# A change to a kernel

A Trainium2 kernel in Tile for eight cores. Each change is traced through the code before it is run; then its result is given, and at the end why.

## The reference

~~~python
import math
import jax, jax.numpy as jnp
from jax import lax
import numpy as np
D_MODEL = 1024
BATCH = 1
SEQ = 1024
DEPTH = 1
CHUNK = 64
HEAD_DIM = 64
POOL_WINDOWS = (2, 4, 8, 16)
POOL_WIDTH = D_MODEL // 4
POOL_GROUP = POOL_WIDTH // len(POOL_WINDOWS)
DSA_WIDTH = 3 * D_MODEL // 8
DSA_HEADS = DSA_WIDTH // HEAD_DIM
FOX_WIDTH = 3 * D_MODEL // 8
FOX_HEADS = FOX_WIDTH // HEAD_DIM
MIX_WIDTH = POOL_WIDTH + DSA_WIDTH + FOX_WIDTH
IDX_HEADS = 8
IDX_DIM = 32
DSA_TOPK_MAX = 256
DSA_QBLOCK = 32
FOX_QBLOCK = 128
RMS_EPS = 1e-6
IN_SIZES = (
    POOL_WIDTH, POOL_WIDTH,
    DSA_WIDTH, DSA_WIDTH, DSA_WIDTH, DSA_WIDTH,
    IDX_HEADS * IDX_DIM, IDX_DIM, IDX_HEADS,
    FOX_WIDTH, FOX_WIDTH, FOX_WIDTH, FOX_WIDTH,
    FOX_HEADS,
)
IN_COLS = 2 * POOL_WIDTH + 4 * DSA_WIDTH + IDX_HEADS * IDX_DIM + IDX_DIM + IDX_HEADS + 4 * FOX_WIDTH + FOX_HEADS
kernel_name = 'hybrid_pool_dsa_fox_chunk_causal'
def rmsnorm(x, g):
    xf = x.astype(jnp.float32)
    y = xf * lax.rsqrt(jnp.mean(xf * xf, axis=-1, keepdims=True) + RMS_EPS)
    return (y * g.astype(jnp.float32)).astype(x.dtype)
def split_columns(z):
    parts = []
    off = 0
    for n in IN_SIZES:
        parts.append(z[..., off:off + n])
        off += n
    return parts
def pool_mixer(v, w_grp, scale):
    B, L, _ = v.shape
    vf = v.astype(jnp.float32)
    cs = jnp.pad(jnp.cumsum(vf, axis=1), ((0, 0), (1, 0), (0, 0)))
    t = jnp.arange(L)
    outs = []
    for gi, w in enumerate(POOL_WINDOWS):
        sl = slice(gi * POOL_GROUP, (gi + 1) * POOL_GROUP)
        c = cs[:, :, sl]
        lo = jnp.maximum(t + 1 - w, 0)
        win_sum = c[:, t + 1] - c[:, lo]
        cnt = (t + 1 - lo).astype(jnp.float32)[None, :, None]
        outs.append(win_sum / cnt - vf[:, :, sl])
    p = jnp.stack(outs, axis=2).astype(v.dtype)
    y = jnp.einsum('blgc,gcd->blgd', p, w_grp).reshape(B, L, POOL_WIDTH)
    return y * scale
def dsa_mixer(q, k, v, iq, ik, iw, topk):
    B, L, H, dh = q.shape
    n_blocks = L // DSA_QBLOCK
    key_pos = jnp.arange(L)
    sm_scale = 1.0 / math.sqrt(dh)
    gather = jax.vmap(lambda arr, idx: arr[idx])
    def block(bi):
        start = bi * DSA_QBLOCK
        qb = lax.dynamic_slice_in_dim(q, start, DSA_QBLOCK, axis=1)
        iqb = lax.dynamic_slice_in_dim(iq, start, DSA_QBLOCK, axis=1)
        iwb = lax.dynamic_slice_in_dim(iw, start, DSA_QBLOCK, axis=1)
        qpos = start + jnp.arange(DSA_QBLOCK)
        limit = (qpos // CHUNK + 1) * CHUNK
        dots = jnp.einsum('bqhd,bsd->bqhs', iqb, ik).astype(jnp.float32)
        score = jnp.einsum('bqh,bqhs->bqs', iwb.astype(jnp.float32), jax.nn.relu(dots))
        admissible = key_pos[None, None, :] < limit[None, :, None]
        score = jnp.where(admissible, score, -jnp.inf)
        _, sel = lax.top_k(score, topk)
        valid = sel < limit[None, :, None]
        kg = gather(k, sel)
        vg = gather(v, sel)
        s = jnp.einsum('bqhd,bqkhd->bqhk', qb, kg).astype(jnp.float32) * sm_scale
        s = jnp.where(valid[:, :, None, :], s, -jnp.inf)
        p = jax.nn.softmax(s, axis=-1).astype(v.dtype)
        return jnp.einsum('bqhk,bqkhd->bqhd', p, vg)
    o = lax.map(block, jnp.arange(n_blocks))
    return jnp.transpose(o, (1, 0, 2, 3, 4)).reshape(B, L, H, dh)
def fox_mixer(q, k, v, log_f):
    B, L, H, dh = q.shape
    sm_scale = 1.0 / math.sqrt(dh)
    F = jnp.transpose(jnp.cumsum(log_f, axis=1), (0, 2, 1))
    outs = []
    for bi in range(L // FOX_QBLOCK):
        s0 = bi * FOX_QBLOCK
        e = s0 + FOX_QBLOCK
        s = jnp.einsum('bqhd,bkhd->bhqk', q[:, s0:e], k[:, :e]).astype(jnp.float32) * sm_scale
        s = s + F[:, :, s0:e, None] - F[:, :, None, :e]
        mask = jnp.arange(s0, e)[:, None] >= jnp.arange(e)[None, :]
        s = jnp.where(mask[None, None], s, -jnp.inf)
        p = jax.nn.softmax(s, axis=-1).astype(v.dtype)
        outs.append(jnp.einsum('bhqk,bkhd->bqhd', p, v[:, :e]))
    return jnp.concatenate(outs, axis=1)
def setup_float32(seed: int = 0) -> dict:
    key = jax.random.key(0)
    ks = jax.random.split(key, 9)
    x = jax.random.normal(ks[0], (BATCH, SEQ, D_MODEL), jnp.float32)
    w_in = jax.random.normal(ks[1], (DEPTH, D_MODEL, IN_COLS), jnp.float32) * D_MODEL ** -0.5
    norm_g = 1.0 + 0.02 * jax.random.normal(ks[2], (DEPTH, D_MODEL), jnp.float32)
    pool_w = jax.random.normal(ks[3], (DEPTH, len(POOL_WINDOWS), POOL_GROUP, POOL_GROUP), jnp.float32) * POOL_GROUP ** -0.5
    pool_scale = 1.0 + 0.1 * jax.random.normal(ks[4], (DEPTH, POOL_WIDTH), jnp.float32)
    fox_bf = 3.0 + 0.5 * jax.random.normal(ks[5], (DEPTH, FOX_HEADS), jnp.float32)
    w_out = jax.random.normal(ks[6], (DEPTH, MIX_WIDTH, D_MODEL), jnp.float32) * MIX_WIDTH ** -0.5
    final_g = 1.0 + 0.02 * jax.random.normal(ks[7], (D_MODEL,), jnp.float32)
    return {'x': x, 'w_in': w_in, 'norm_g': norm_g, 'pool_w': pool_w, 'pool_scale': pool_scale,
            'fox_bf': fox_bf, 'w_out': w_out, 'final_g': final_g}
def reference_float32(x, w_in, norm_g, pool_w, pool_scale, fox_bf, w_out, final_g):
    B, L, _ = x.shape
    topk = min(DSA_TOPK_MAX, L // 4)
    idx_w_scale = IDX_HEADS ** -0.5
    for layer in range(DEPTH):
        h = rmsnorm(x, norm_g[layer])
        z = jnp.einsum('bld,dc->blc', h, w_in[layer])
        (pv, pg, dq, dk, dv, dg, iq, ik, iw, fq, fk, fv, fg, ff) = split_columns(z)
        a_out = pool_mixer(pv, pool_w[layer], pool_scale[layer]) * jax.nn.silu(pg)
        b_o = dsa_mixer(dq.reshape(B, L, DSA_HEADS, HEAD_DIM), dk.reshape(B, L, DSA_HEADS, HEAD_DIM),
                        dv.reshape(B, L, DSA_HEADS, HEAD_DIM), iq.reshape(B, L, IDX_HEADS, IDX_DIM),
                        ik, iw * idx_w_scale, topk)
        b_out = b_o.reshape(B, L, DSA_WIDTH) * jax.nn.silu(dg)
        log_f = jax.nn.log_sigmoid(ff.astype(jnp.float32) + fox_bf[layer].astype(jnp.float32))
        c_o = fox_mixer(fq.reshape(B, L, FOX_HEADS, HEAD_DIM), fk.reshape(B, L, FOX_HEADS, HEAD_DIM),
                        fv.reshape(B, L, FOX_HEADS, HEAD_DIM), log_f)
        c_out = c_o.reshape(B, L, FOX_WIDTH) * jax.nn.silu(fg)
        mixed = jnp.concatenate([a_out, b_out, c_out], axis=-1)
        x = x + jnp.einsum('blc,cd->bld', mixed, w_out[layer])
    return rmsnorm(x, final_g)
_drawn_inputs = setup_float32
def setup_float32(seed=0):
    import zlib
    import numpy as np
    out = dict(_drawn_inputs(seed))
    spreads = {}
    factors = {'norm_g': 5.933, 'fox_bf': 4.402, 'final_g': 2.861}
    for name, (base, spread) in spreads.items():
        noise = np.random.default_rng([zlib.crc32(name.encode()), seed]).standard_normal(out[name].shape)
        drawn = base * np.exp(spread * noise) if base else spread * noise
        out[name] = __import__('jax').numpy.asarray(drawn.astype(out[name].dtype))
    for name, factor in factors.items():
        out[name] = (out[name] * factor).astype(out[name].dtype)
    return out
def setup_inputs():
    return {k: jnp.asarray(v).astype(jnp.bfloat16) for k, v in setup_float32(0).items()}
def reference(**inputs):
    out = reference_float32(**{k: v.astype(jnp.float32) for k, v in inputs.items()})
    return jax.tree.map(lambda v: v.astype(jnp.bfloat16), out)
~~~

## The kernel

This version passes the check below. Parts that the changes do not touch are left out, as marked.

~~~python
import contextlib
import numpy as np
from concourse import mybir
import concourse.bass as bass
from concourse.libnrt import PhysicalAddress, get_dma_mask_from_physical, logical_to_physical_core_id
F32 = mybir.dt.float32
F16 = mybir.dt.float16
BF = mybir.dt.bfloat16
ALU = mybir.AluOpType
ACT = mybir.ActivationFunctionType
GROUPS = [list(range(8))]
NITER = 9
NEG = -30000.0
def input_shard_spec():
    return {}
def _consts():
    p = np.arange(128)
    g, i = p // 16, p % 16
    lim = np.zeros((8, 128, 8), np.float32)
    pool = np.zeros((8, 128, 8, 128), np.float16)
    for c in range(8):
# ... lines 22 to 24 left out
        lim[c, :, 0] = pos
        lim[c, :, 1] = n
        lim[c, :, 2] = 1024.0 / n2
# ... lines 28 to 32 left out
        lim[c, :, 3] = 1 - 1024.0 / n2
        lim[c, :, 2] = 1024.0 / n2 * (hi - lo) ** 2
        lim[c, :, 5] = -1024.0 / n2
        lim[c, :, 6] = -lo / (hi - lo)
        lim[c, :, 7] = np.where(n > 256, 3e38, -1e29)
        hpos = 128 * g + 16 * ((c + 7) % 8) + i
        for wi, wd in enumerate((2, 4, 8, 16)):
# ... lines 40 to 49 left out
    cst = np.zeros((128, 408), np.float32)
    q2 = np.arange(128)
    cst[:, 0:128] = np.eye(128)
    cst[:, 128:256] = (q2[:, None] % 16 == (np.arange(128) // 8)[None, :])
    cst[:, 256:384] = (q2[:, None] <= q2[None, :])
    cst[:, 384:392] = (q2[:, None] // 16 == np.arange(8)[None, :])
    cst[:, 392:408] = (q2[:, None] // 8 == np.arange(16)[None, :])
    return lim, pool, cst
def kernel(tc, ins, outs):
    nc = tc.nc
    x, w_in, norm_g, pool_w = ins["x"], ins["w_in"], ins["norm_g"], ins["pool_w"]
    pool_scale, fox_bf, w_out, final_g = ins["pool_scale"], ins["fox_bf"], ins["w_out"], ins["final_g"]
    out = outs[0]
    lim_t, pool_t, cst_t = _consts()
    lim_d = nc.inline_tensor(lim_t, name="limtab")
    pool_d = nc.inline_tensor(pool_t, name="pooltab")
# ... lines 66 to 71 stand in the diff
        sb = es.enter_context(tc.sbuf_pool(name="sb", bufs=1))
        wk = es.enter_context(tc.sbuf_pool(name="wk", bufs=2))
        ps = es.enter_context(tc.psum_pool(name="ps", bufs=2))
        es.enter_context(tc.manual_schedule())
        def T(shape, dt, name, tag=None):
            if tag:
                return sb.tile(shape, dt, name=name, tag=tag)
            return sb.tile(shape, dt, name=name)
        def big():
            return ps.tile([128, 1024], F32, name="big", tag="big", bufs=3)
        def small(shape=(128, 512), dt=F32):
            return ps.tile(list(shape), dt, name="small", tag="small", bufs=2)
        mm = nc.tensor.matmul
        dma = nc.sync.dma_start
        vec, act, pl = nc.vector, nc.scalar, nc.gpsimd
        def later(inst, after):
            tc.add_manual_dep(inst.ins, after.ins.name, mybir.DependencyInfo(mybir.DependencyClass.Sync, mybir.DependencyReason.DATA), reason="later")
        def bcast(dst, src, **kw):
            with tc.collective(replica_groups=GROUPS, shared_outs=[dst], sems=1) as cc:
                o = kw.pop("view", dst)
                cc.remote_dma_broadcast_einops(o, src, remote_sem=cc.sems[0], **kw)
                cc.wait_inc(cc.sems[0], 16, acquire=[dst])
        ROWS = dict(repeat="R (g i) f -> S (R i) g f", sizes=dict(i=16))
        HV = [slice(0, 4), slice(4, 8)]
        H2 = [slice(0, 512), slice(512, 1024)]
        cst = T([128, 408], BF, "cst")
# ... lines 98 to 103 stand in the diff
        widx = T([128, 8, 296], BF, "widx", tag="s_e")
        dma(out=widx[:], in_=wv[:, :, 2048:2344])
        wff = T([128, 8, 6], BF, "wff")
        dma(out=wff[:], in_=wv[:, :, 3880:3886])
        bfB = T([128, 6], BF, "bfB")
        dma(out=bfB[:], in_=fox_bf[0:1, :].broadcast_to([128, 6]))
        wk_ = [T([128, 8, 384], BF, "wk%d" % a, tag="t_wk%d" % a) for a in range(2)]
        wv_ = [T([128, 8, 384], BF, "wv%d" % a, tag="t_wv%d" % a) for a in range(2)]
        wq_ = [T([128, 8, 384], BF, "wq%d" % a, tag="t_wq%d" % a) for a in range(2)]
        wg_ = [T([128, 8, 384], BF, "wg%d" % a) for a in range(2)]
        wp = T([128, 8, 512], BF, "wp")
# ... lines 115 to 123 stand in the diff
        def const(v, name):
            t = T([128, 1], F32, name)
            vec.memset(t[:], v)
            return t
        tiny, one1, mhalf = const(1e-20, "tiny"), const(1.0, "one1"), const(-0.5, "mhalf")
        th = const(0.5, "th")
        wrm = T([128, 512], F16, "wrm")
        vec.memset(wrm[:], 0.0)
        L = T([128, 1152], F16, "L")
        key = T([128, 1024], F32, "key", tag="s_c")
        pl.iota(key[:], pattern=[[1, 1024]], base=0, channel_multiplier=0, allow_small_or_imprecise_dtypes=True)
        key8 = T([128, 8], F32, "key8")
        pl.tensor_copy(key8[:], key[:, 0:8])
        on32 = T([128, 128], F32, "on32")
        pl.memset(on32[:], 1.0)
        on16 = T([128, 128], F16, "on16")
        pl.memset(on16[:], 1.0)
        idb = cst[:, 0:128]
        idn = T([128, 128], F16, "idn")
        pl.tensor_copy(idn[:], idb)
        id32 = T([128, 128], F32, "id32")
        pl.tensor_copy(id32[:], idb)
        sel = T([128, 24], F32, "sel")
        pl.tensor_copy(sel[:], cst[:, 384:408])
        pl.memset(L[:].bitcast(F32), 0.0)
        vos = [T([128, 6, 65], F16, "vo%d" % a) for a in range(2)]
        for a in range(2):
            pl.memset(vos[a][:, :, 64:65], 1.0)
        psc_ = ps.tile([128, 1024], F32, name="score", tag="big", bufs=3)
        def warm(n):
            for _ in range(n):
                mm(psc_[:, 0:512], wrm[:, 0:128], wrm[:], start=True, stop=True)
        warm(9)
        junkA = T([128, 1024], BF, "junkA")
        def rstd(xt, name):
            ss = T([128, 1], F32, "ss" + name)
            act.activation(out=junkA[:], in_=xt, func=ACT.Square, scale=1.0 / 32, accum_out=ss[:])
            r = T([128, 1], F32, "r" + name)
# ... lines 162 to 171 stand in the diff
        warm(2)
        xg = T([128, 8, 128], F32, "xg", tag="s_f")
        hb = T([128, 8, 128], BF, "hb")
        lb = T([128, 8, 128], BF, "lb")
        for s in HV:
            vec.tensor_tensor(out=xg[:, s, :], in0=px[:, s, :], in1=gT[:, s, None].broadcast_to([128, 4, 128]), op=ALU.mult)
        ro = rstd(xo[:], "o")
        dg = T([128, 128], F32, "dg")
        pl.tensor_scalar(out=dg[:], in0=id32[:], scalar1=ro[:], scalar2=None, op0=ALU.mult)
        for s in HV:
            act.copy(hb[:, s, :], xg[:, s, :])
            vec.tensor_tensor(out=lb[:, s, :], in0=xg[:, s, :], in1=hb[:, s, :], op=ALU.subtract)
        pl.memset(Qa[0][64:67], -1.0)
        for a in range(2):
            pl.memset(Qa[a][64:65].bitcast(F32), 0.0)
        pi = big()
        for k in range(8):
            mm(pi[:, 0:296], hb[:, k, :], widx[:, k, :], start=(k == 0), stop=False)
        prb = small()
        mm(prb[:, 0:128], on32[:], dg[:], start=True, stop=True)
        for k in range(8):
            mm(pi[:, 0:296], lb[:, k, :], widx[:, k, :], start=False, stop=(k == 7))
        warm(3)
        rB = T([128, 128], F32, "rB")
        act.copy(rB[:], prb[:, 0:128])
        hT = T([128, 8, 128], F16, "hT")
        for s in HV:
            vec.tensor_tensor(out=hT[:, s, :], in0=xg[:, s, :], in1=rB[:, None, :].broadcast_to([128, 4, 128]), op=ALU.mult)
        zi = T([128, 296], F32, "zi")
        act.activation(out=zi[:, 256:296], in_=pi[:, 256:296], func=ACT.Copy, scale=ro[:])
        ziop = act.activation(out=zi[:, 0:256], in_=pi[:, 0:256], func=ACT.Copy, scale=ro[:])
        k3 = T([128, 96], F16, "k3")
        vec.tensor_copy(k3[:, 0:32], zi[:, 256:288])
        vec.tensor_tensor(out=k3[:, 32:64], in0=zi[:, 256:288], in1=k3[:, 0:32], op=ALU.subtract)
        vec.tensor_copy(k3[:, 64:96], zi[:, 256:288])
        pk = small([96, 128], F16)
        nc.tensor.transpose(pk[:], k3[:], idn[:])
        k3T = T([96, 128], F16, "k3T")
# ... lines 210 to 217 stand in the diff
        iqv = zi[:, 0:256].rearrange("p (h d) -> p h d", h=8)
        q3 = T([128, 8, 96], F16, "q3")
        act.copy(q3[:, :, 32:64], iqv)
        vec.tensor_copy(q3[:, :, 0:32], iqv)
        vec.tensor_tensor(out=q3[:, :, 64:96], in0=iqv, in1=q3[:, :, 0:32], op=ALU.subtract)
        A = T([128, 16, 8], F32, "A")
        pl.tensor_tensor(
            out=A[:], in0=cst[:, 128:256].rearrange("p (q h) -> p q h", h=8),
            in1=zi[:, None, 288:296].broadcast_to([128, 16, 8]), op=ALU.mult)
        u = T([128, 6], F32, "u")
        vec.tensor_tensor(out=u[:], in0=pff[:, 0:6], in1=bfB[:], op=ALU.add)
        ua = T([128, 6], F32, "ua")
        act.activation(out=ua[:], in_=u[:], func=ACT.Abs)
        act.activation(out=ua[:], in_=ua[:], func=ACT.Exp, scale=-1.0)
        act.activation(out=ua[:], in_=ua[:], func=ACT.Ln, bias=one1[:])
        lf = T([128, 6], F32, "lf")
        lfop = vec.scalar_tensor_tensor(out=lf[:], in0=u[:], scalar=0.0, in1=ua[:], op0=ALU.min, op1=ALU.subtract)
        lfg = T([128, 8, 6], F32, "lfg")
        bcast(lfg[:], lf[:], **ROWS)
        def proj_T(w3, pt, ts=range(3)):
            for t in ts:
                for k in range(8):
                    mm(pt[:, 128 * t:128 * t + 128], w3[:, k, 128 * t:128 * t + 128], hT[:, k, :], start=(k == 0), stop=(k == 7))
        def k_evac(a, pt):
            kT = T([64, 16, 6, 8], F16, "kT%d" % a)
            v = pt[:, 0:384].rearrange("p (t g i) -> p t g i", t=3, i=16)
            d = kT[:].rearrange("p i (t two) g -> p two t g i", two=2)
            act.copy(d[:, 0], v[0:64])
            op = act.copy(d[:, 1], v[64:128])
            bcast(Kg[a][0:64], kT[:].rearrange("p i h g -> p (i h g)"), view=Kg[a][0:64].rearrange("p (r i) h g -> p r (i h g)", r=8), repeat="R p f -> S p R f")
            return op
        def v_mm(a, pv):
            for k in range(8):
                mm(pv[:, 0:384], hT[:, k, :], wv_[a][:, k, :], start=(k == 0), stop=(k == 7))
        def v_evac(a, pv):
            op = act.copy(vos[a][:, :, 0:64], pv[:, 0:384].rearrange("p (h d) -> p h d", d=64))
            bcast(Vg[a][:], vos[a][:].rearrange("p h d -> p (h d)"), **ROWS)
            return op
        def q_evac(a, pt, on_act):
            v = pt[:, 0:384].rearrange("p (t q) -> p t q", q=128)
            d = Qa[a][0:64].rearrange("p (t two) q -> p two t q", two=2)
            for j in range(2):
                if on_act:
                    act.activation(out=d[:, j], in_=v[64 * j:64 * j + 64], func=ACT.Copy, scale=0.125)
                else:
                    vec.tensor_scalar(out=d[:, j], in0=v[64 * j:64 * j + 64], scalar1=0.125, scalar2=None, op0=ALU.mult)
        pkq = big()
        proj_T(wk_[0], pkq[:, 0:512], ts=[0, 1])
        pq = small([96, 8, 128], F16)
        for h in range(8):
            nc.tensor.transpose(pq[:, h, :], q3[:, h, :], idn[:])
        plw = small()
        mm(plw[:, 0:8], A[:].rearrange("p q h -> p (q h)"), sel[:, 0:8], start=True, stop=True)
        proj_T(wk_[0], pkq[:, 0:512], ts=[2])
        iqT = T([96, 128, 8], F16, "iqT", tag="t_iqT")
        act.copy(iqT[:, 64:128, :].rearrange("p q h -> p h q"), pq[:, :, 64:128])
        vec.tensor_copy(iqT[:, 0:64, :].rearrange("p q h -> p h q"), pq[:, :, 0:64])
        iwc = T([128, 8], F32, "iwc")
        vec.tensor_copy(iwc[:], plw[:, 0:8])
        vec.tensor_tensor(
# ... lines 278 to 287 stand in the diff
        l16 = T([128, 2, 48], F16, "l16")
        lgv = lfg[:].rearrange("p g h -> p (g h)")
        pl.tensor_copy(l16[:, 0], lgv)
        pl.tensor_tensor(out=l16[:, 1], in0=lgv, in1=l16[:, 0], op=ALU.subtract)
        maskC = T([128, 1024], F16, "maskC")
        Rs = {}
        pds = {}
        def dots(g):
            n = 128 * (g + 1)
            pd = big() if g >= 4 else small()
            for h0 in range(0, n, 512):
                m = min(512, n - h0)
                rhs = ikg[:].rearrange("p r (g i) -> p g r i", i=16)[:, h0 // 128:(h0 + m) // 128]
                mm(pd[:, h0:h0 + m], iqT[:, 16 * g:16 * g + 16, :].rearrange("p q h -> p (q h)"), rhs, start=True, stop=True)
            pds[g] = pd
        def relu(g):
# ... lines 304 to 308 left out
            if g % 2 == 1:
                act.activation(out=R[:, 0:n], in_=pds[g][:, 0:n], func=ACT.Relu)
# ... lines 311 to 313 left out
        def score(g):
            n = 128 * (g + 1)
            for h0 in range(0, n, 512):
                m = min(512, n - h0)
                mm(psc_[:, h0:h0 + m], L[:, 128 * g:128 * g + 128], Rs[g][:, h0:h0 + m], start=(g == 7), stop=(g == (0 if h0 == 0 else 4)))
        def dr(*gs):
            for g in gs:
# ... lines 321 to 359 stand in the diff
        vec.bn_aggr(out=mv[:], in_=bst[:])
        vec.scalar_tensor_tensor(out=m2[:], in0=mv[:, 0:1], scalar=lim[:, 3:4], in1=mv[:, 0:1], op0=ALU.mult, op1=ALU.mult)
        vec.scalar_tensor_tensor(out=va[:], in0=m2[:], scalar=mv[:, 1:2], in1=tiny[:], op0=ALU.add, op1=ALU.max)
        vec.tensor_scalar(out=va[:], in0=va[:], scalar1=lim[:, 2:3], scalar2=None, op0=ALU.mult)
        vec.tensor_scalar(out=nb[:], in0=mv[:, 0:1], scalar1=lim[:, 5:6], scalar2=None, op0=ALU.mult)
# ... lines 365 to 388 stand in the diff
        nm16 = T([128, 12], F16, "nm16")
        junkS = T([128, 1024], BF, "junkS")
        junk16 = T([128, 1024], F16, "junk16")
        def max_S(a, h, mask=None):
            pS = big()
            kk = 67 if a == 0 else 64
            for hf in range(2):
                rhs = Kg[a][0:kk, :, h, 4 * hf:4 * hf + 4].rearrange("p m g -> p g m")
                mm(pS[:, 512 * hf:512 * hf + 512], Qa[a][0:kk, h, :], rhs, start=True, stop=mask is None)
                if mask is not None:
                    mm(pS[:, 512 * hf:512 * hf + 512], idn[:], mask[:, 512 * hf:512 * hf + 512], start=False, stop=True)
            return pS
        S16s = {}
        def fox_S(h):
            pS = max_S(0, h, maskC)
            S16s[h] = wk.tile([128, 1024], F16, name="S16", tag="R", bufs=3)
            return act.copy(S16s[h][:], pS[:])
        def fox_max(h):
            vec.tensor_scalar(out=junk16[:], in0=S16s[h][:], scalar1=1.0, scalar2=-60000.0, op0=ALU.mult, op1=ALU.max, accum_out=mx[:, h:h + 1])
        def dsa_max(h, pS):
            vec.tensor_tensor_reduce(out=junkS[:], in0=pS[:], in1=maskD[:], op0=ALU.add, op1=ALU.max, scale=1.0, scalar=-1e30, accum_out=mx[:, 6 + h:7 + h])
            vec.tensor_scalar(out=nm16[:, 6 + h:7 + h], in0=mx[:, 6 + h:7 + h], scalar1=-1.0, scalar2=None, op0=ALU.mult)
        def negmax(a, h0, n, pm):
            j0 = 6 * a + h0
            for j in range(n):
                mm(pm[64:65, 128 * j:128 * j + 128], nm16[:, j0 + j:j0 + j + 1], idn[:], start=True, stop=True)
            act.copy(Qa[a][64:65, h0:h0 + n, :], pm[64:65, 0:128 * n].rearrange("p (h q) -> p h q", q=128))
        def att_S(a, h, mask, pS):
            kk = 67 if a == 0 else 65
            for kb in range(8):
# ... lines 419 to 421 left out
                mm(pS[:, o:o + w], Kg[a][0:kk, :, h, kb], Qa[a][0:kk, h, q0:128], start=True, stop=False)
                m1 = min(128, 16 * (kb + 1)) if a == 0 else 128
                mm(pS[:, o:o + m1 - q0], mask[:, 128 * kb:128 * kb + 128], idn[:, q0:m1], start=False, stop=True)
        cnt = [0]
        def att_E(pS):
            pt = PTs[cnt[0] % 3]
            cnt[0] += 1
            act.activation(out=pt[:, 0:4, :], in_=pS[:, 0:512].rearrange("p (k q) -> p k q", q=128), func=ACT.Exp)
            act.activation(out=pt[:, 4:8, 64:128], in_=pS[:, 512:768].rearrange("p (k q) -> p k q", q=64), func=ACT.Exp)
            return pt
        def att_V(a, h, pt, po):
            for kb in range(8):
                mm(po[:, 65 * h:65 * h + 65], pt[:, kb, :], Vg[a][:, kb, 65 * h:65 * h + 65], start=(kb == 0), stop=(kb == 7))
        def att_fin(po, c0):
            rv = T([128, 6], F32, "rv%d" % c0)
            pv = po[:, 0:390].rearrange("p (h e) -> p h e", e=65)
            vec.reciprocal(rv[:, :, None], pv[:, :, 64:65])
            o = T([128, 6, 64], F16, "o%d" % c0)
            vec.tensor_tensor(out=o[:], in0=pv[:, :, 0:64], in1=rv[:, :, None].broadcast_to([128, 6, 64]), op=ALU.mult)
            return o
        def gate(o, c0, eng):
            eng.tensor_tensor(out=mixed[:, c0:c0 + 384], in0=o[:].rearrange("p h d -> p (h d)"), in1=G[:, c0:c0 + 384], op=ALU.mult)
        def silu(pz, c0, n):
            gt = wk.tile([128, 768], F32, name="gt", tag="gt", bufs=1)
            gh = wk.tile([128, 768], F16, name="gh", tag="gh", bufs=1)
            act.activation(out=gh[:, 0:n], in_=pz, func=ACT.Copy, scale=0.5)
            act.activation(out=gt[:, 0:n], in_=pz, func=ACT.Tanh, scale=0.5)
            pl.tensor_tensor(out=gt[:, 0:n], in0=gt[:, 0:n], in1=gh[:, 0:n], op=ALU.mult)
            pl.tensor_tensor(out=G[:, c0:c0 + n], in0=gt[:, 0:n], in1=gh[:, 0:n], op=ALU.add)
        def gates():
            pgz = big()
            for (o0, n0, wt) in ((0, 384, lambda k: wg_[0][:, k, :]), (384, 128, lambda k: wg_[1][:, k, 0:128]), (512, 256, lambda k: wg_[1][:, k, 128:384])):
                for k in range(8):
                    mm(pgz[:, o0:o0 + n0], hT[:, k, :], wt(k), start=(k == 0), stop=(k == 7))
            silu(pgz[:, 0:768], 256, 768)
        def pool_1():
            ppv = small()
            for k in range(8):
                mm(ppv[:], hT[:, k, :], wp[:, k, :], start=(k == 0), stop=(k == 7))
            pvs = T([128, 256], F16, "pvs")
            pvop = act.copy(pvs[:], ppv[:, 0:256])
            pvg = T([128, 8, 256], F16, "pvg")
            bcast(pvg[:], pvs[:], repeat="R p f -> S p R f")
            silu(ppv[:, 256:512], 0, 256)
# ... lines 466 to 483 stand in the diff
            return [wo0[:, 0], wo0[:, 1], wo2[:, 0], wo2[:, 1], wo2[:, 2], wo5[:, 0], wo5[:, 1], wo5[:, 2]]
        cn = T([128, 1], F32, "cn")
        ta = T([128, 1], F32, "ta")
        pts = {}
        poF = None
        def fox_neg(h0):
            vec.tensor_scalar(out=nm16[:, h0:h0 + 3], in0=mx[:, h0:h0 + 3], scalar1=-1.0, scalar2=None, op0=ALU.mult)
            negmax(0, h0, 3, small())
        def fox_att(h):
# ... lines 493 to 498 stand in the diff
            vec.tensor_scalar(out=junk16[:], in0=u16[:], scalar1=th[:], scalar2=0.0, op0=ALU.is_ge, op1=ALU.add, accum_out=cn[:])
# ... lines 500 to 550 stand in the diff
        rj = T([128, 1], F32, "rj")
        vec.tensor_scalar(out=rj[:], in0=cn[:], scalar1=-1.0, scalar2=255.0, op0=ALU.mult, op1=ALU.add)
        vec.tensor_scalar(out=rj[:], in0=rj[:], scalar1=7.0, scalar2=0.0, op0=ALU.min, op1=ALU.max)
        m8 = T([128, 8], F32, "m8")
        vec.max(out=m8[:], in_=w2[:])
        vec.tensor_scalar(out=oh[:], in0=key8[:], scalar1=rj[:], scalar2=None, op0=ALU.is_equal)
        tau = T([128, 1], F32, "tau")
        oj = T([128, 8], F32, "oj")
        vec.tensor_tensor_reduce(out=oj[:], in0=oh[:], in1=m8[:], op0=ALU.mult, op1=ALU.add, scale=1.0, scalar=0.0, accum_out=tau[:])
        vec.tensor_scalar(out=tau[:], in0=tau[:], scalar1=-1e29, scalar2=lim[:, 7:8], op0=ALU.max, op1=ALU.min)
        maskD = T([128, 1024], F16, "maskD")
        vec.tensor_scalar(out=maskD[:], in0=sc[:], scalar1=tau[:], scalar2=NEG, op0=ALU.is_lt, op1=ALU.mult)
        mT = T([128, 8, 128], F16, "mT", tag="t_iqT")
        def mix_T(k0, k1):
            pt = small([128, 8, 128], F16)
            for k in range(k0, k1):
                nc.tensor.transpose(pt[:, k, :], mixed[:, 128 * k:128 * k + 128], idn[:])
            act.copy(mT[:, k0:k1, :], pt[:, k0:k1, :])
        def out_mm(py2, k0, k1):
# ... lines 570 to 640 stand in the diff
~~~

## The check

Each version is built for the chip and then run in the instruction-level simulator with its race detector on. The run must end, and the outputs must be finite and agree with the reference within bounds. A version can fail by a data race, a semaphore race, a deadlock, NaN or inf, wrong values, a read of memory that it has not written, or a refusal by the build. The simulator fills memory that was never written with NaN and refuses most reads of bytes that still belong to an earlier tile. Tile gives a tile its slot at its first write; tiles of one tag take their slots in the order in which the code first writes them, while other ready work may be reordered; a deadlock over slots is found when the kernel is built.

## Change 1, to the kernel above

~~~diff
--- before.py
+++ after.py
@@ -66,6 +66,7 @@
     one_d = nc.inline_tensor(np.ones((1, 6144), np.float16), name="onetab")
     cst_d = nc.inline_tensor(cst_t.astype(mybir.dt.np(BF)), name="csttab")
     pid = nc.sync.partition_id()
+    pida = nc.scalar.partition_id()
     wv = w_in[0].rearrange("(k p) c -> p k c", p=128)
     ENG = mybir.EngineType
     with contextlib.ExitStack() as es:
@@ -98,6 +99,8 @@
         act.dma_start(out=cst[:], in_=cst_d[:, :])
         g8 = T([8, 128], BF, "g8")
         act.dma_start(out=g8[:], in_=norm_g[0].rearrange("(k p) -> k p", k=8))
+        lim = T([128, 8], F32, "lim")
+        act.dma_start(out=lim[:], in_=lim_d[bass.ds(pida, 1), :, :].rearrange("o p t -> (o p) t"))
         act.preload_act_table_set("natural_log_exp_and_others")
         xo = T([128, 1024], BF, "xo")
         dma(out=xo[:], in_=x[0].rearrange("(g c i) d -> c g i d", g=8, c=8)[bass.ds(pid, 1), :, :, :].rearrange("o g i d -> (o g) i d"))
@@ -115,9 +118,7 @@
         Qa = [T([67, 6, 128], F16, "QaF"), T([65, 6, 128], F16, "QaD")]
         Kg = [T([67, 128, 6, 8], F16, "KgF", tag="t_kg"), T([65, 128, 6, 8], F16, "KgD")]
         Vg = [T([128, 8, 390], F16, "VgF"), T([128, 8, 390], F16, "VgD")]
-        lim = T([128, 8], F32, "lim")
         dma(out=wk_[0][:], in_=wv[:, :, 2728:3112])
-        dma(out=lim[:], in_=lim_d[bass.ds(pid, 1), :, :].rearrange("o p t -> (o p) t"))
         dma(out=wq_[0][:], in_=wv[:, :, 2344:2728])
         for a in range(2):
             dma(out=Kg[a][64:65].rearrange("o m h g -> o (m h g)"), in_=one_d[:, :])
@@ -162,10 +163,13 @@
             pl.tensor_scalar(out=ss[:], in0=ss[:], scalar1=1e-6, scalar2=None, op0=ALU.add)
             pl.tensor_tensor(out=r[:], in0=ss[:], in1=mhalf[:], op=ALU.pow)
             return r
+        addm = T([128, 1024], F32, "addm")
+        vec.tensor_scalar(out=addm[:], in0=key[:], scalar1=lim[:, 1:2], scalar2=-1e30, op0=ALU.is_ge, op1=ALU.mult)
+        vec.scalar_tensor_tensor(out=addm[:], in0=key[:], scalar=-1e-6, in1=addm[:], op0=ALU.mult, op1=ALU.add)
         gT = T([128, 8], F32, "gT")
         pg = small([128, 8], BF)
         nc.tensor.transpose(pg[:], g8[:], cst[0:8, 0:8])
-        vec.tensor_copy(gT[:], pg[:])
+        act.copy(gT[:], pg[:])
         px = small([128, 8, 128], BF)
         for k in range(8):
             nc.tensor.transpose(px[:, k, :], xo[:, 128 * k:128 * k + 128], idb)
@@ -210,8 +214,7 @@
         k3op = vec.tensor_copy(k3T[:], pk[:])
         ikg = T([96, 8, 128], F16, "ikg")
         bcast(ikg[:], k3T[:], repeat="R p f -> S p R f")
-        later(dma(out=wv_[0][:], in_=wv[:, :, 3112:3496]), ziop)
-        later(dma(out=wk_[1][:], in_=wv[:, :, 896:1280]), k3op)
+        later(dma(out=wv_[0][:], in_=wv[:, :, 3112:3496]), k3op)
         pff = small()
         for k in range(8):
             mm(pff[:, 0:6], hT[:, k, :], wff[:, k, :], start=(k == 0), stop=(k == 7))
@@ -278,10 +281,6 @@
             out=L[:].rearrange("p (g c) -> p g c", c=144)[:, :, 0:16],
             in0=sel[:, None, 8:24].broadcast_to([128, 8, 16]), in1=iwc[:, :, None].broadcast_to([128, 8, 16]), op=ALU.mult)
         k0op = k_evac(0, pkq[:, 0:512])
-        proj_T(wq_[0], pkq[:, 512:1024])
-        q_evac(0, pkq[:, 512:1024], False)
-        addm = T([128, 1024], F32, "addm")
-        vec.tensor_scalar(out=addm[:], in0=key[:], scalar1=lim[:, 1:2], scalar2=-1e30, op0=ALU.is_ge, op1=ALU.mult)
         PTs = [T([128, 8, 128], F16, "PT%d" % j) for j in range(3)]
         for t in PTs:
             pl.memset(t[:, 4:8, 0:64], 0.0)
@@ -321,39 +320,43 @@
                 dots(g)
             for g in gs:
                 relu(g)
-        pv0 = big()
-        v_mm(0, pv0)
-        v0op = v_evac(0, pv0)
-        warm(1)
         dr(7, 6, 3, 2)
         score(7)
         dr(5)
         score(6)
         dr(4)
+        pf = small()
+        for j in range(2):
+            mm(pf[:, 0:48], cst[:, 256:384], l16[:, j, :], start=(j == 0), stop=False)
+        for j in range(2):
+            for g in range(7):
+                mm(pf[:, 6 * g + 6:48], on16[:], l16[:, j, None, 6 * g:6 * g + 6].broadcast_to([128, 7 - g, 6]), start=False, stop=(j == 1 and g == 6))
         score(3)
         dr(1)
+        Fc = T([128, 48], F32, "Fc")
+        F16t = T([128, 2, 48], F16, "F16t")
+        vec.tensor_copy(Fc[:].rearrange("p (h g) -> p h g", h=6), pf[:, 0:48].rearrange("p (g h) -> p h g", h=6))
+        vec.tensor_copy(F16t[:, 0, :], Fc[:])
+        fop = vec.tensor_tensor(out=F16t[:, 1, :], in0=Fc[:], in1=F16t[:, 0, :], op=ALU.subtract)
+        for a in range(2):
+            dma(out=Kg[0][65 + a:66 + a].rearrange("o m h g -> o m (h g)"), in_=F16t[:, a, :])
+        dma(out=wk_[1][:], in_=wv[:, :, 896:1280])
+        dma(out=wv_[1][:], in_=wv[:, :, 1280:1664])
         score(2)
         dr(0)
         score(5)
         score(4)
         score(1)
         score(0)
-        pf = small()
-        first = True
-        for j in range(2):
-            mm(pf[:, 0:48], cst[:, 256:384], l16[:, j, :], start=first, stop=False)
-            first = False
-        for j in range(2):
-            for g in range(7):
-                mm(pf[:, 6 * g + 6:48], on16[:], l16[:, j, None, 6 * g:6 * g + 6].broadcast_to([128, 7 - g, 6]), start=False, stop=(j == 1 and g == 6))
+        pq0 = small()
+        proj_T(wq_[0], pq0)
+        pv0 = small()
+        v_mm(0, pv0)
         bst = T([128, 2, 6], F32, "bst")
         mv = T([128, 2], F32, "mv")
         sc = T([128, 1024], F32, "sc", tag="s_d")
         u16 = T([128, 1024], F16, "u16")
         m2, va, rs, nb = (T([128, 1], F32, n) for n in ("m2", "va", "rs", "nb"))
-        Fc = T([128, 48], F32, "Fc")
-        F16t = T([128, 2, 48], F16, "F16t")
-        vec.scalar_tensor_tensor(out=addm[:], in0=key[:], scalar=-1e-6, in1=addm[:], op0=ALU.mult, op1=ALU.add)
         vec.bn_stats(out=bst[:, 1, :], in_=psc_[:, 512:1024])
         vec.tensor_tensor(out=sc[:, 512:1024], in0=psc_[:, 512:1024], in1=addm[:, 512:1024], op=ALU.add)
         vec.bn_stats(out=bst[:, 0, :], in_=psc_[:, 0:512])
@@ -365,24 +368,16 @@
         pl.tensor_tensor(out=rs[:], in0=va[:], in1=mhalf[:], op=ALU.pow)
         pl.tensor_scalar(out=nb[:], in0=rs[:], scalar1=nb[:], scalar2=lim[:, 6:7], op0=ALU.mult, op1=ALU.add)
         vec.tensor_tensor(out=sc[:, 0:512], in0=psc_[:, 0:512], in1=addm[:, 0:512], op=ALU.add)
-        for s in (H2[1], H2[0]):
-            act.activation(out=u16[:, s], in_=sc[:, s], func=ACT.Relu, scale=rs[:], bias=nb[:])
-        vec.tensor_copy(Fc[:].rearrange("p (h g) -> p h g", h=6), pf[:, 0:48].rearrange("p (g h) -> p h g", h=6))
-        vec.tensor_copy(F16t[:, 0, :], Fc[:])
-        fop = vec.tensor_tensor(out=F16t[:, 1, :], in0=Fc[:], in1=F16t[:, 0, :], op=ALU.subtract)
-        for a in range(2):
-            dma(out=Kg[0][65 + a:66 + a].rearrange("o m h g -> o m (h g)"), in_=F16t[:, a, :])
-        mop = vec.tensor_scalar(out=maskC[:], in0=key[:], scalar1=lim[:, 0:1], scalar2=NEG, op0=ALU.is_gt, op1=ALU.mult)
+        maskC_op = vec.tensor_scalar(out=maskC[:], in0=key[:], scalar1=lim[:, 0:1], scalar2=NEG, op0=ALU.is_gt, op1=ALU.mult)
+        q_evac(0, pq0, True)
+        v0op = v_evac(0, pv0)
         act.preload_act_table_set("exp_and_others")
+        later(dma(out=wg_[1][:], in_=wv[:, :, 3496:3880]), v0op)
+        dma(out=wg_[0][:], in_=wv[:, :, 1664:2048])
         ptab = T([128, 8, 128], F16, "ptab")
         pw = T([64, 4, 64], BF, "pw")
         psc = T([64, 256], BF, "psc")
         gF = T([128, 1024], BF, "gF")
-        later(dma(out=wv_[1][:], in_=wv[:, :, 1280:1664]), k0op)
-        later(dma(out=wg_[1][:], in_=wv[:, :, 3496:3880]), v0op)
-        dma(out=wg_[0][:], in_=wv[:, :, 1664:2048])
-        dma(out=wp[:], in_=wv[:, :, 0:512])
-        dma(out=wq_[1][:], in_=wv[:, :, 512:896])
         mixed = T([128, 1024], F16, "mixed")
         G = T([128, 1024], F16, "G")
         mx = T([128, 12], F32, "mx")
@@ -466,18 +461,15 @@
             pvh = T([128, 256], F16, "pvh")
             hbk = (pid + 7) % 8
             dma(out=pvh[:], in_=pvg[:, bass.ds(hbk, 1), :].rearrange("p o f -> p (o f)"))
-            dma(out=ptab[:], in_=pool_d[bass.ds(pid, 1), :, :, :].rearrange("o p s t -> (o p) s t"))
-            dma(out=pw[:], in_=pool_w[0].rearrange("g c d -> c g d"))
-            dma(out=psc[:], in_=pool_scale[0:1, :].broadcast_to([64, 256]))
             pws = T([64, 256], F16, "pws")
             pl.tensor_tensor(out=pws[:], in0=pw[:].rearrange("p g d -> p (g d)"), in1=psc[:], op=ALU.mult)
-            return pvs, pvh, pws, pvop
-        def load_out(after):
+            return pvs, pvh, pws
+        def load_out():
             wo5 = T([128, 3, 1024], BF, "wo5", tag="t_wk0")
             wo0 = T([128, 2, 1024], BF, "wo0", tag="t_wq0")
             wo2 = T([128, 3, 1024], BF, "wo2", tag="t_wv0")
             wov = w_out[0].rearrange("(k p) c -> p k c", p=128)
-            later(dma(out=wo5[:], in_=wov[:, 5:8]), after)
+            dma(out=wo5[:], in_=wov[:, 5:8])
             dma(out=wo0[:], in_=wov[:, 0:2])
             dma(out=wo2[:], in_=wov[:, 2:5])
             dma(out=gF[:], in_=final_g[:].rearrange("(o d) -> o d", o=1).broadcast_to([128, 1024]))
@@ -493,6 +485,15 @@
             pS = big()
             att_S(0, h, maskC, pS)
             pts[h] = att_E(pS)
+        fox_S(0)
+        fox_S(1)
+        act.activation(out=u16[:, H2[1]], in_=sc[:, H2[1]], func=ACT.Relu, scale=rs[:], bias=nb[:])
+        vec.tensor_scalar(out=u16[:, H2[0]], in0=sc[:, H2[0]], scalar1=rs[:], scalar2=nb[:], op0=ALU.mult, op1=ALU.add)
+        pk1 = small()
+        proj_T(wk_[1], pk1)
+        k1op = k_evac(1, pk1)
+        later(dma(out=wq_[1][:], in_=wv[:, :, 512:896]), k1op)
+        fox_S(2)
         w = 0.5
         for it in range(NITER):
             w *= 0.5
@@ -500,51 +501,50 @@
             vec.tensor_scalar(out=ta[:], in0=cn[:], scalar1=256.0, scalar2=2 * w, op0=ALU.is_ge, op1=ALU.mult)
             step, op = (w, ALU.subtract) if it < NITER - 1 else (2.0 ** -11, ALU.add)
             vec.scalar_tensor_tensor(out=th[:], in0=ta[:], scalar=step, in1=th[:], op0=op, op1=ALU.add)
+            if it <= 5:
+                fox_max(it)
             if it == 0:
-                fox_S(0)
-                fox_S(1)
-                pk1 = small()
-                proj_T(wk_[1], pk1)
-                k_evac(1, pk1)
-                fox_S(2)
+                fox_S(3)
                 pv1 = small()
                 v_mm(1, pv1)
-                v_evac(1, pv1)
-            if 1 <= it <= 6:
-                fox_max(it - 1)
+                v1op = v_evac(1, pv1)
+                later(dma(out=wp[:], in_=wv[:, :, 0:512]), v1op)
+                dma(out=ptab[:], in_=pool_d[bass.ds(pid, 1), :, :, :].rearrange("o p s t -> (o p) s t"))
+                dma(out=pw[:], in_=pool_w[0].rearrange("g c d -> c g d"))
+                dma(out=psc[:], in_=pool_scale[0:1, :].broadcast_to([64, 256]))
             if it == 1:
-                fox_S(3)
-                gates()
+                fox_S(4)
             if it == 2:
-                fox_S(4)
-                pvs, pvh, pws, pvop = pool_1()
-                wo = load_out(pvop)
-            if it == 3:
                 fox_S(5)
                 fox_neg(0)
                 fox_att(0)
-            if it == 4:
+            if it == 3:
                 fox_att(1)
                 poF = small()
                 att_V(0, 0, pts[0], poF)
-            if it == 5:
+            if it == 4:
+                gates()
                 fox_att(2)
                 att_V(0, 1, pts[1], poF)
-            if it == 6:
+            if it == 5:
                 fox_neg(3)
                 fox_att(3)
                 att_V(0, 2, pts[2], poF)
-            if it == 7:
+            if it == 6:
                 pq1 = small()
                 proj_T(wq_[1], pq1)
                 q_evac(1, pq1, True)
+                fox_att(4)
+                att_V(0, 3, pts[3], poF)
+            if it == 7:
+                fox_att(5)
+                att_V(0, 4, pts[4], poF)
         c16 = T([128, 1024], F16, "c16")
         vec.tensor_scalar(out=c16[:], in0=u16[:], scalar1=th[:], scalar2=0.0, op0=ALU.is_ge, op1=ALU.add, accum_out=cn[:])
-        for h in (4, 5):
-            fox_att(h)
-            att_V(0, h - 1, pts[h - 1], poF)
+        pvs, pvh, pws = pool_1()
+        wo = load_out()
+        att_V(0, 5, pts[5], poF)
         pM = {h: max_S(1, h) for h in range(2)}
-        att_V(0, 5, pts[5], poF)
         w2 = T([128, 1024], F32, "w2", tag="s_c")
         vec.scalar_tensor_tensor(out=w2[:], in0=c16[:], scalar=-1e30, in1=sc[:], op0=ALU.mult, op1=ALU.add)
         oh = T([128, 8], F32, "oh")
@@ -570,71 +570,91 @@
             for hf in range(2):
                 for k in range(k0, k1):
                     mm(py2[:, 512 * hf:512 * hf + 512], mT[:, k, :], wo[k][:, 512 * hf:512 * hf + 512], start=False, stop=(k == 4))
+        def fill(pS, n):
+            for _ in range(n):
+                mm(pS[:, 0:512], wrm[:, 0:128], wrm[:], start=True, stop=True)
+        poD = small()
+        oD = T([128, 6, 64], F16, "oD")
+        rvD = T([128, 6], F32, "rvD")
+        def dsa_fin(h0, h1):
+            pv = poD[:, 65 * h0:65 * h1].rearrange("p (h e) -> p h e", e=65)
+            vec.reciprocal(rvD[:, h0:h1, None], pv[:, :, 64:65])
+            vec.tensor_tensor(out=oD[:, h0:h1], in0=pv[:, :, 0:64], in1=rvD[:, h0:h1, None].broadcast_to([128, h1 - h0, 64]), op=ALU.mult)
+            vec.tensor_tensor(out=mixed[:, 256 + 64 * h0:256 + 64 * h1], in0=oD[:, h0:h1].rearrange("p h d -> p (h d)"), in1=G[:, 256 + 64 * h0:256 + 64 * h1], op=ALU.mult)
         dsa_max(0, pM[0])
         oF = att_fin(poF, 640)
         gate(oF, 640, pl)
-        ya = T([128, 2, 8, 512], BF, "ya", tag="t_kg")
+        ya = T([128, 2, 7, 512], BF, "ya", tag="t_kg")
         pl.memset(ya[:].rearrange("p a r d -> p (a r d)").bitcast(F32), 0.0)
         dsa_max(1, pM[1])
-        poD = small()
         pts = {}
         for h in range(6):
             pS = big()
+            fill(pS, 6 if h == 0 else 1)
             negmax(1, h, 1, pS[:, 896:1024])
             att_S(1, h, maskD, pS)
             pts[h] = att_E(pS)
+            if h >= 1:
+                att_V(1, h - 1, pts[h - 1], poD)
             if h + 2 < 6:
                 pM[h + 2] = max_S(1, h + 2)
                 dsa_max(h + 2, pM[h + 2])
-            if h >= 1:
-                att_V(1, h - 1, pts[h - 1], poD)
-            if h == 1:
+            if h == 0:
                 ppT = small()
                 for w in range(4):
                     mm(ppT[0:64, 128 * w:128 * w + 128], pvs[:, 64 * w:64 * w + 64], ptab[:, w, :], start=True, stop=False)
                     mm(ppT[0:64, 128 * w:128 * w + 128], pvh[:, 64 * w:64 * w + 64], ptab[:, 4 + w, :], start=False, stop=True)
                 pT = T([64, 512], F16, "pT")
                 act.copy(pT[:], ppT[0:64, :])
-            if h == 2:
+            if h == 1:
                 py = small()
                 for w in range(4):
                     mm(py[:, 64 * w:64 * w + 64], pT[:, 128 * w:128 * w + 128], pws[:, 64 * w:64 * w + 64], start=True, stop=True)
                 vec.tensor_tensor(out=mixed[:, 0:256], in0=py[:, 0:256], in1=G[:, 0:256], op=ALU.mult)
+            if h == 2:
+                mix_T(5, 8)
             if h == 3:
-                mix_T(5, 8)
+                mix_T(0, 2)
             if h == 4:
-                mix_T(0, 2)
                 py2 = big()
                 for hf in range(2):
                     mm(py2[:, 512 * hf:512 * hf + 512], idn[:], xo[:, 512 * hf:512 * hf + 512], start=True, stop=False)
                 out_mm(py2, 5, 8)
+                dsa_fin(0, 4)
         out_mm(py2, 0, 2)
+        mix_T(2, 4)
         att_V(1, 5, pts[5], poD)
-        gate(att_fin(poD, 256), 256, vec)
-        warm_t = small()
-        for _ in range(3):
-            mm(warm_t[:], wrm[:, 0:128], wrm[:], start=True, stop=True)
-        mix_T(2, 5)
-        out_mm(py2, 2, 5)
-        ry = rstd(py2[:], "y")
+        dsa_fin(4, 6)
+        out_mm(py2, 2, 4)
+        mix_T(4, 5)
+        out_mm(py2, 4, 5)
+        ss2 = T([128, 2], F32, "ss2")
+        ry = T([128, 1], F32, "ry")
+        for i, c in enumerate(H2):
+            act.activation(out=junkA[:, c], in_=py2[:, c], func=ACT.Square, scale=1.0 / 32, accum_out=ss2[:, i:i + 1])
         y = T([128, 1024], F32, "y", tag="s_e")
         yo = T([128, 1024], BF, "yo")
-        for s in H2:
-            vec.tensor_tensor(out=y[:, s], in0=py2[:, s], in1=gF[:, s], op=ALU.mult)
-        for s in H2:
-            vec.tensor_scalar(out=yo[:, s], in0=y[:, s], scalar1=ry[:], scalar2=None, op0=ALU.mult)
+        for c in H2:
+            vec.tensor_tensor(out=y[:, c], in0=py2[:, c], in1=gF[:, c], op=ALU.mult)
+        pl.tensor_scalar(out=ry[:], in0=ss2[:, 1:2], scalar1=ss2[:, 0:1], scalar2=1e-6, op0=ALU.add, op1=ALU.add)
+        pl.tensor_tensor(out=ry[:], in0=ry[:], in1=mhalf[:], op=ALU.pow)
+        for c in H2:
+            vec.tensor_scalar(out=yo[:, c], in0=y[:, c], scalar1=ry[:], scalar2=None, op0=ALU.mult)
         with tc.collective(replica_groups=GROUPS, shared_outs=[ya[:]], sems=2) as cc:
             for arm in tc.SwitchCoreId([ENG.Pool]):
                 rank = arm.logical % 8
                 chip = [logical_to_physical_core_id(arm.logical - rank + r, arm.node_id_4) for r in range(8)]
                 masks = [get_dma_mask_from_physical(c, chip[0]) for c in chip]
                 pa = PhysicalAddress.from_phys(chip[0], node_id=arm.node_id_4)
-                for a in range(2):
-                    cc.remote_dma(ya[:, a, rank, :], yo[:, H2[a]], remote_sem=cc.sems[a], pid=pa.pnc, routing_id=pa.rid, dma_engine_mask=masks[rank])
+                for a in range(2) if rank else ():
+                    cc.remote_dma(ya[:, a, rank - 1, :], yo[:, H2[a]], remote_sem=cc.sems[a], pid=pa.pnc, routing_id=pa.rid, dma_engine_mask=masks[rank])
                 if rank == 0:
+                    cc.wait_entry_barrier(synchronizes=[ya[:]])
                     for a in range(2):
-                        cc.wait_inc(cc.sems[a], sum(bin(m).count("1") for m in masks), acquire=[ya[:, a]])
+                        cc.wait_inc(cc.sems[a], sum(bin(m).count("1") for m in masks[1:]), acquire=[ya[:, a]])
+        ov = out[0].rearrange("(g c i) d -> c g i d", g=8, c=8)
+        dma(out=ov[0], in_=yo[:])
         for a in range(2):
-            for c in range(8):
+            for c in range(1, 8):
                 eng = nc.sync if c % 2 == 0 else nc.scalar
-                eng.dma_start(out=out[0].rearrange("(g c i) d -> c g i d", g=8, c=8)[c][:, :, H2[a]], in_=ya[:, a, c, :])
+                eng.dma_start(out=ov[c][:, :, H2[a]], in_=ya[:, a, c - 1, :])
~~~

### Trace

1. Hunks, in order.
 - `pida` is added. `lim` moves to the ScalarE DMA queue; its sync load goes.
 - `addm` is built before `gT`, and the `gT` evacuation moves to ScalarE.
 - The `wv_[0]` load is gated on `k3op`. `wk_[1]` and `wv_[1]` load after the F rows.
 - `wq_[0]` goes from `pkq[:, 512:1024]` to a `small()`. `pf` and `Fc` move between scores. `pv0` follows the scores.
 - `q_evac(0)` goes to ScalarE, `maskC` comes earlier, and the loads of `wg_`, `wp`, `wq_[1]`, `ptab`, `pw`, `psc` move.
 - `fox_S(0..2)` precede the bisection. Half of `u16` is made on VectorE without Relu. The fox steps are renumbered, and `pool_1` and `load_out` follow the loop.
 - The DSA loop gets `fill` and `dsa_fin`; the pool pieces and `mix_T` come one head earlier. The final norm is split in halves.
 - `ya` has 7 senders. Rank 0 sends nothing, calls `wait_entry_barrier`, and stores `yo` directly.

2. Early names. `addm` reads `key` (the `pl.iota` stands earlier) and `lim` (the ScalarE DMA stands earlier). The DMA's offset register `pida` belongs to the issuing engine. `addm` is untagged and its two writes keep their order. `act.copy(gT[:], pg[:])` reads BF from PSUM and writes F32 to SBUF, which ScalarE may do.

3. Small PSUM slots in the score phase (3 big × 2 banks + 2 small = 8 banks). `dots(3)` and `dots(2)` take both smalls and their relus release them. `pf` takes one; `dots(1)` takes the other. Does `dots(0)` stall for ever? It needs a release: relu(1) precedes it in code, and the `Fc` copy, `pf`'s only reader, is also written before `dr(0)`. That copy waits on `pf`'s matmuls, hence on `l16` and the `lfg` broadcast, which waits on no score; what else it waits on is written before `dr(0)` too. `pq0` and `pv0` follow and are released by `q_evac(0, pq0, True)` and `v_evac`. No cycle results. The relu buffers' allocation lines are left out, but the order of `dr` and `score` calls is unchanged.

4. `pf` flags: j=0 starts over all 48 columns, the rest accumulate, and the last has j=1, g=6. No other matmul writes that bank in between, so the bits cleared by the start belong to this group alone. This equals the former `first` logic.

5. Fox order. `S16` has tag "R", bufs=3. Heads 0, 1 and 2 fill it before the loop. Trip 0 runs `fox_max(0)`, then `fox_S(3)`. Trip 1 runs `fox_max(1)`, `fox_S(4)`. Trip 2 runs `fox_max(2)`, `fox_S(5)`. Each allocation follows the release it needs. `fox_neg(0)` at trip 2 reads `mx[:, 0:3]`, now complete. `fox_neg(3)` at trip 5 follows `fox_max(5)`.
 Could `fox_S` read row 64 of `Qa[0]` after negmax filled it? All six `fox_S` calls are written before `fox_neg(0)`, so the row is still zero. Rows 65 and 66 of `Kg[0]` are loaded from `F16t` before the first `fox_S`, and `maskC` is written before it too.

6. Probabilities. `fox_att(0..5)` run at trips 2 to 7. `att_V(0,0..4)` run at trips 3 to 7 and `att_V(0,5)` after. `PTs[cnt % 3]`: head 3 reuses buffer 0 at trip 5, after `att_V(0,0)` at trip 3. `gates()` takes one big with no other held by an unreached reader. `poF` keeps one small from trip 3; `fox_neg(3)`, `pq1`, `ppv` use the other in turn, each with its reader already issued.

7. `u16` without Relu. `vec.tensor_scalar(out=u16[:, H2[0]], ... scalar1=rs[:], scalar2=nb[:], op0=ALU.mult, op1=ALU.add)` leaves negatives. Can the threshold reach them? `th` starts at 0.5 and falls by 0.25 down to 2^-9 over eight trips, to no less than 2^-9; the last trip adds. Negatives always compare false, as zero did.
 Masked keys hold about -1e30 in `sc`, so the product lies beyond fp16 range and may become -inf in `u16`. Its readers are the two `is_ge` forms, which give 0 or 1; `w2` uses `c16` and the finite fp32 `sc`. No arithmetic touches the -inf, so no NaN or output inf follows. Whether a non-finite intermediate is refused by itself is not stated: the check names the outputs. The Trainium skill does not say how this fp16 conversion rounds. This stays open as the weakest place.

8. DMA moves. `wp`, `ptab`, `pw`, `psc` are loaded in trip 0, before `pool_1`. `wg_` precedes `gates`. `wq_[1]` is gated on `k1op` and used at trip 6. Dropping `later` from `wo5` leaves the tag releases of `t_wk0`, `t_wq0`, `t_wv0`, whose projections were all issued earlier. `pool_1` and `load_out` return what their new callers unpack.

9. DSA loop. Bigs: `pM[0]`, `pM[1]`, `pS`; `pM[2]` follows `dsa_max(0)`. At h=4 no new `pM` comes, so `py2` and `pS` fit. `fill` writes `pS[:, 0:512]`, which `att_S` rewrites with starts on the same engine.
 Smalls: `poD` is first written at h=1, after `ppT` at h=0. At that point `att_fin(poF, 640)` has been issued, so `poF`'s slot is free. `py` takes `ppT`'s slot after the `pT` copy, and each `mix_T` follows in that slot.

10. `dsa_fin(0, 4)` at h=4 comes after `att_V(1, 3)` in the same trip. It writes mixed 256:512, that is k=2 and 3, read by `mix_T(2, 4)`. `dsa_fin(4, 6)` writes 512:640, read by `mix_T(4, 5)`. `att_V(1,4)` starts later in that bank and clears bits only; finished heads keep their data, as the Trainium skill's PSUM page states. `out_mm` covers 5–7, 0–1, 2–3, 4, and stops at k=4.

11. Final norm: `ss2` holds two half sums with scale 1/32, then GpSimd adds both and 1e-6 and raises to -0.5. All operands are SBUF, legal there. The reader is the `yo` multiply.

12. Gather. Ranks 1–7 write `ya[:, a, rank - 1]`; rank 0 waits for the sum over `masks[1:]`, matching seven senders. Could a sender land before rank 0's memset of `ya`? `cc.wait_entry_barrier(synchronizes=[ya[:]])` is placed in the arm that no longer sends, and `ya` remains a shared output of the collective. Stores read `ya[:, a, c - 1]` for c=1..7. `ov[0]` takes `yo`: 8×16×1024 against 128×1024 elements; rank 0's rows are g-major, as `xo` was loaded.

13. Weighing: slots, tags, flags and receive counts close. The riskiest new access is the unclamped fp16 half of `u16`, closed for values by `op0=ALU.is_ge` with `th` at least 2^-9; a refusal of -inf on the way remains the main danger. The forecast is that the version passes.

Verdict before the run: it passes the check (chance of passing: 70 in 100).

### Result

The version produced NaN or inf.

~~~text
concourse.bass_interp.WorkerFailure: Worker process crashed during simulation: 4 (exit code 1), 5 (exit code 1), 6 (exit code 1), 8 (exit code 1)
Worker 4 raised bass_rust.NonfiniteError: u16_464 has 16384 nonfinite elements, 12.5%
(The other workers' errors are in this exception's `raised`, and on stderr.)
~~~

## Trying a fix

Step 7 names it. Worker 4's `u16_464` is `u16`; masked keys below 512, for cores 0 to 3, number (448+320+192+64)·16 = 16384, or 12.5% of 128·1024. `u16` needs its clamp before fp16; the dead fp32 `addm` keeps the half on VectorE.

~~~diff
--- before.py
+++ after.py
@@ -489,5 +489,6 @@
         fox_S(1)
         act.activation(out=u16[:, H2[1]], in_=sc[:, H2[1]], func=ACT.Relu, scale=rs[:], bias=nb[:])
-        vec.tensor_scalar(out=u16[:, H2[0]], in0=sc[:, H2[0]], scalar1=rs[:], scalar2=nb[:], op0=ALU.mult, op1=ALU.add)
+        vec.tensor_scalar(out=addm[:, H2[0]], in0=sc[:, H2[0]], scalar1=rs[:], scalar2=nb[:], op0=ALU.mult, op1=ALU.add)
+        vec.tensor_scalar(out=u16[:, H2[0]], in0=addm[:, H2[0]], scalar1=0.0, scalar2=None, op0=ALU.max)
         pk1 = small()
         proj_T(wk_[1], pk1)
~~~

The affine result stays near -1e30 times `rs`, finite in fp32 unless `rs` is extreme, and the maximum with 0 precedes the fp16 write, as Relu did. `addm` has no later reader in the printed lines, and no space is added. The run stopped before the final gather, so a race there, around the moved entry barrier, could still show; the rest of the trace makes a pass the likelier outcome. Chance of passing: 77 in 100.

The patched version passed the check.

The run confirms that clamping in fp32 before the fp16 write clears the fault and that nothing it hid fails this check; the patched version was not run on a chip. The patch cures it, at the price of a second VectorE instruction for this half; the other half kept its Relu. The try's "(448+320+192+64)·16" takes its limits from the reference, since the lines that compute `n`, which `lim[c, :, 1] = n` stores, are left out: they are likely the same.

## Why change 1 failed

The deciding rule is the check's own: a version fails by NaN or inf, and the message shows that this includes an intermediate tile, not only the outputs. Before the change `func=ACT.Relu` covered both halves, so every masked value became 0 before the fp16 write.

On a chip only the checker objects: `u16` is read only by `is_ge` against a `th` of at least 2^-9, which is false for any such value (not run).

The trace in hindsight. Step 7 reached the line and left the question open: "Whether a non-finite intermediate is refused by itself is not stated: the check names the outputs." That reading was too narrow. The check also lists NaN or inf as a failure of its own, without limiting it to the outputs.

The step wrote that the product "may become -inf" but did not count the masked positions in columns 0:512. By the reference's limit they are present on every core in the low groups, so for any ordinary `rs` values beyond the fp16 range were certain to reach that write.

Step 13's "closed for values by `op0=ALU.is_ge`" is true of the output values, and the step named a refusal of -inf as the main danger; its false step is the forecast of a pass, since nothing closed the non-finite store. Step 7's lower bound of 2^-9 for `th` recounts correctly. The patched version passed, so the check found no second fault.

To carry over. When a Relu or other clamp is dropped from a write into fp16, check whether the input carries a mask sentinel such as -1e30; under this check a non-finite intermediate fails even if only comparisons read it.
